# A change to a kernel

A Trainium2 kernel in Tile for eight cores. Each change is traced through the code before it is run; then its result is given, and at the end why.

## The inputs

From the reference program:

~~~python
D_MODEL = 1024
BATCH = 1
SEQ = 256
DEPTH = 2
HEAD_DIM = 64
A_HEADS = 4
MOBA_BLOCK = 256
MOBA_TOPK = 3
MOBA_Q_CHUNK = 128
B_HEADS = 8
B_KV_HEADS = 2
WINDOW = 128
C_HEADS = 4
SB_Q_BLOCK = 128
MEM_LEN = 256
X_HEADS = 4
X_HEAD_DIM = 128
D_FF = 2816
N_EXPERTS = 8
TOP_K = 2
D_FF_EXPERT = 3584
ROPE_THETA = 10000.0
EPS = 1e-6
N_BRANCH = 3
A_W = A_HEADS * HEAD_DIM
B_QW = B_HEADS * HEAD_DIM
B_KVW = B_KV_HEADS * HEAD_DIM
C_W = C_HEADS * HEAD_DIM
X_W = X_HEADS * X_HEAD_DIM
IN_W = 3 * A_W + B_QW + 2 * B_KVW + 3 * C_W + N_BRANCH * D_MODEL
N_DENSE = (DEPTH + 1) // 2
N_MOE = DEPTH // 2
kernel_name = "hybrid_moba_swa_stickbreak_gated_moe"
F32 = jnp.float32
_drawn_inputs = setup_float32
def setup_float32(seed: int = 0) -> dict:
    key = jax.random.key(0)
    ks = jax.random.split(key, 24)
    def w(k, shape, fan_in):
        return jax.random.normal(k, shape, F32) * (fan_in ** -0.5)
    def gain(k, shape):
        return 1.0 + 0.02 * jax.random.normal(k, shape, F32)
    return {
        "x": jax.random.normal(ks[0], (BATCH, SEQ, D_MODEL), F32),
        "mem": jax.random.normal(ks[1], (BATCH, MEM_LEN, D_MODEL), F32),
        "norm_mix": gain(ks[2], (DEPTH, D_MODEL)),
        "w_in": w(ks[3], (DEPTH, D_MODEL, IN_W), D_MODEL),
        "w_proj_a": w(ks[4], (DEPTH, A_W, D_MODEL), A_W),
        "w_proj_b": w(ks[5], (DEPTH, B_QW, D_MODEL), B_QW),
        "w_proj_c": w(ks[6], (DEPTH, C_W, D_MODEL), C_W),
        "w_mix_out": w(ks[7], (DEPTH, D_MODEL, D_MODEL), D_MODEL),
        "sinks": 0.5 * jax.random.normal(ks[8], (DEPTH, B_HEADS), F32),
        "norm_cross": gain(ks[9], (DEPTH, D_MODEL)),
        "norm_mem": gain(ks[10], (DEPTH, D_MODEL)),
        "w_xq": w(ks[11], (DEPTH, D_MODEL, X_W), D_MODEL),
        "w_xkv": w(ks[12], (DEPTH, D_MODEL, 2 * X_W), D_MODEL),
        "w_xo": w(ks[13], (DEPTH, X_W, D_MODEL), X_W),
        "norm_ffn": gain(ks[14], (DEPTH, D_MODEL)),
        "ffn_gate": w(ks[15], (N_DENSE, D_MODEL, D_FF), D_MODEL),
        "ffn_up": w(ks[16], (N_DENSE, D_MODEL, D_FF), D_MODEL),
        "ffn_down": w(ks[17], (N_DENSE, D_FF, D_MODEL), D_FF),
        "moe_router": w(ks[18], (N_MOE, D_MODEL, N_EXPERTS), D_MODEL),
        "moe_gate": w(ks[19], (N_MOE, N_EXPERTS, D_MODEL, D_FF_EXPERT), D_MODEL),
        "moe_up": w(ks[20], (N_MOE, N_EXPERTS, D_MODEL, D_FF_EXPERT), D_MODEL),
        "moe_down": w(ks[21], (N_MOE, N_EXPERTS, D_FF_EXPERT, D_MODEL), D_FF_EXPERT),
        "final_norm": gain(ks[22], (D_MODEL,)),
    }
def setup_float32(seed=0):
    import zlib
    import numpy as np
    out = dict(_drawn_inputs(seed))
    spreads = {}
    factors = {'sinks': 4.112,
     'norm_cross': 4.447,
     'norm_mem': 2.782,
     'final_norm': 7.996,
     'norm_ffn': 2.719}
    for name, (base, spread) in spreads.items():
        noise = np.random.default_rng([zlib.crc32(name.encode()), seed]).standard_normal(out[name].shape)
        drawn = base * np.exp(spread * noise) if base else spread * noise
        out[name] = jnp.asarray(drawn.astype(out[name].dtype))
    for name, factor in factors.items():
        out[name] = (out[name] * factor).astype(out[name].dtype)
    return out
def setup_inputs():
    return {k: jnp.asarray(v).astype(jnp.bfloat16) for k, v in setup_float32(0).items()}
~~~

## The kernel

This version passes the check below. Parts that the changes do not touch are left out, as marked.

~~~python
import numpy as np
import concourse.bass as bass
from concourse import mybir
BF = mybir.dt.bfloat16
F32 = mybir.dt.float32
F16 = mybir.dt.float16
ACT = mybir.ActivationFunctionType
OP = mybir.AluOpType
AX = mybir.AxisListType
GROUPS = [list(range(8))]
EPS = 1e-6
NEG = -1e30
def input_shard_spec():
    c8 = ("core_a", "core_b", "hbm")
    return {
        "x": (None, c8, None),
        "ffn_gate": (None, None, c8),
        "ffn_up": (None, None, c8),
        "ffn_down": (None, c8, None),
        "moe_gate": (None, c8, None, None),
        "moe_up": (None, c8, None, None),
        "moe_down": (None, c8, None, None),
    }
def make_consts():
# ... lines 25 to 29 left out
    inv = 10000.0 ** (-np.arange(half, dtype=np.float32) / half)
    ang = np.arange(256, dtype=np.float32)[:, None] * inv[None, :].astype(np.float32)
    cos, sin = np.cos(ang).T, np.sin(ang).T
    rows = np.arange(128)
    ctab = cos[rows % 32, :].astype(np.float32)
    sgn = np.where((rows % 64) < 32, 1.0, -1.0)[:, None].astype(np.float32)
    stab = sin[rows % 32, :].astype(np.float32) * sgn
    qs = np.where(rows < 64, 0.125, 1.0)[:, None].astype(np.float32)
    rope = np.concatenate([ctab * qs, stab * qs], axis=1)
    q = np.arange(128)[:, None]
    k = np.arange(256)[None, :]
    masks = np.zeros((2, 128, 512), np.float32)
    for h in range(2):
# ... lines 43 to 45 left out
    mb = np.zeros((128, 386), np.float32)
    k1 = np.arange(128)[None, :]
    mb[:, 0:128] = np.where(k1 <= q, 0.0, NEG)
    rel = (128 + q) - k
    mb[:, 129:385] = np.where((rel >= 0) & (rel < 128), 0.0, NEG)
    return ident, perm, rope, masks, mb
def kernel(tc, ins, outs):
# ... lines 53 to 58 left out
    moec = np.zeros((32, 256), np.float16)
    moec[:, 0:32] = np.arange(32)[:, None] < np.arange(32)[None, :]
    moec[np.arange(32), 32 + 96 + np.arange(32)] = 1.0
    d_moe = nc.inline_tensor(moec, name="c_moe")
    d_mb = nc.inline_tensor(mb.astype(ml_dtypes.bfloat16), name="c_mb")
    V, S, G, PE, SP = nc.vector, nc.scalar, nc.gpsimd, nc.tensor, nc.sync
# ... lines 65 to 74 left out
    with ExitStack() as es:
        cp = es.enter_context(tc.sbuf_pool(name="cp", bufs=1))
        wp = es.enter_context(tc.sbuf_pool(name="wp", bufs=1))
        ap = es.enter_context(tc.sbuf_pool(name="ap", bufs=1))
# ... lines 79 to 81 left out
        def ps(name="ps", bank=None):
            if bank is None:
                bank = banks[turn[0] % len(banks)]
                turn[0] += 1
            return pp.tile([128, 512], F32, name=name, tag="b%d" % bank)
        def wt_(shape, name, offset):
            return wp.tile(shape, BF, name=name, tag=name, offset=offset)
        loads = []
        depth = [3]
        def wdma(out, in_):
            i = SP.dma_start(out=out, in_=in_)
            if len(loads) >= depth[0]:
                tc.add_manual_dep(i.ins, loads[-depth[0]].ins.name, mybir.DependencyInfo(mybir.DependencyClass.Sync, mybir.DependencyReason.DATA), reason="bounded queue")
            loads.append(i)
        def job(f, *a):
            f(*a)
        x_tok = ap.tile([32, 1024], BF, name="x_tok", tag="mm")
        SP.dma_start(out=x_tok[:], in_=ins["x"][0])
        ip = cp.tile([128, 256], F16, name="ip")
        nc.scalar.dma_start(out=ip[:], in_=d_ip[:])
        rp = cp.tile([128, 2, 256], F32, name="rp")
        mbt = [cp.tile([128, 386], BF, name="mb%d" % l) for l in range(2)]
        I16, PERM = ip[:, 0:128], ip[:, 128:256]
        A = nc.scalar
        mem_tok = ap.tile([128, 2, 1024], BF, name="mem_tok", tag="hp")
        SP.dma_start(out=mem_tok[:], in_=ins["mem"][0].rearrange("(m p) d -> p m d", p=128))
        grow = cp.tile([72, 128], BF, name="grow")
# ... lines 109 to 111 left out
        W = {}
        def alloc_layer(l):
            W["qkv", l] = wt_([128, 8, 9, 64], "wqkv%d" % l, 0)
            W["gate", l] = wt_([128, 8, 384], "wgate%d" % l, 9216)
            W["proj", l] = wt_([128, 8, 1024], "wproj%d" % l, 16384)
            W["mix", l] = wt_([128, 8, 1024], "wmix%d" % l, 32768)
            W["xq", l] = wt_([128, 8, 512], "wxq%d" % l, 49152)
            W["wo", l] = wt_([128, 4, 1024], "wo%d" % l, 57344)
            W["xkv", l] = wt_([128, 8, 2, 128], "wxkv%d" % l, 65536)
        def q_qkv(l, order):
            w = ins["w_in"][l].rearrange("(k p) n -> p k n", p=128)
            offs = [0 + sp_h2 * 64, 256 + sp_h2 * 64, 768 + sp_pid * 64, 1280 + sp_h4 * 64,
                    1536 + sp_h2 * 64, 1792 + sp_h2 * 64, 512 + sp_h2 * 64, 1408 + sp_h4 * 64,
                    2048 + sp_h2 * 64]
            for j in order:
                job(lambda j=j: wdma(W["qkv", l][:, :, j, :], w[:, :, bass.ds(offs[j], 64)]))
        def q_gate(l):
            w = ins["w_in"][l].rearrange("(k p) n -> p k n", p=128)
            for h in range(4):
                job(lambda h=h: wdma(W["gate", l][:, 2 * h:2 * h + 2], w[:, 2 * h:2 * h + 2, bass.ds(2304 + sp_pid * 384, 384)]))
        COLS = tuple(slice(256 * i, 256 * i + 256) for i in range(4))
        def q_rows(key, l, src, k0, kn, step):
            v = src.rearrange("(k p) n -> p k n", p=128)
            for k in range(0, kn, step):
                wdma(W[key, l][:, k0 + k:k0 + k + step, :], v[:, k:k + step, :])
        def q_cols(tile_, src, k0, kn):
            v = src.rearrange("(k p) n -> p k n", p=128)
            for c in COLS:
                wdma(tile_[:, k0:k0 + kn, c], v[:, 0:kn, c])
        def q_proja(l):
            q_rows("proj", l, ins["w_proj_a"][l], 0, 2, 1)
        def q_projcb(l):
            q_rows("proj", l, ins["w_proj_c"][l], 6, 2, 1)
            q_cols(W["proj", l], ins["w_proj_b"][l], 2, 4)
        def q_mix(l):
            for h in range(2):
                q_cols(W["mix", l], ins["w_mix_out"][l][512 * h:512 * h + 512], 4 * h, 4)
        def q_k332(tile_, v):
            for k, n in ((0, 3), (3, 3), (6, 2)):
                wdma(tile_[:, k:k + n], v[:, k:k + n])
        def q_xq(l):
            q_k332(W["xq", l], ins["w_xq"][l].rearrange("(k p) n -> p k n", p=128))
        def q_wo(l):
            q_cols(W["wo", l], ins["w_xo"][l], 0, 4)
        def q_xkv(l, halves=(0, 1)):
            src = ins["w_xkv"][l].rearrange("(k p) n -> p k n", p=128)
            for i in halves:
                wdma(W["xkv", l][:, :, i, :], src[:, :, bass.ds(512 * i + sp_h2 * 128, 128)])
        alloc_layer(0)
        mk = cp.tile([128, 512], BF, name="mk")
# ... lines 162 to 183 left out
        wr = cp.tile([128, 8, 8], BF, name="wr")
# ... lines 185 to 187 left out
        def moe_alloc(i):
            c, w = i // 3, i % 3
            mw[i] = wt_([128, 4, 1024] if w == 2 else [128, 8, 512], "mw%d" % i, spots[i % 15])
        def q_moe(i):
            c, w = i // 3, i % 3
            cs = slice(c * 512, (c + 1) * 512)
            if w == 2:
                src = ins["moe_down"][0, 0, cs, :].rearrange("(k p) n -> p k n", p=128)
                last = (slice(0, 512), slice(512, 768), slice(768, 1024))
                for c in last if i == 20 else (slice(0, 384), slice(384, 768), slice(768, 1024)):
                    wdma(mw[i][:, :, c], src[:, :, c])
            else:
                src = ins[("moe_gate", "moe_up")[w]][0, 0, :, cs].rearrange("(k p) n -> p k n", p=128)
                q_k332(mw[i], src)
        tri = cp.tile([32, 32], F16, name="tri")
        SP.dma_start(out=tri[:], in_=d_moe[:, 0:32])
        shift = cp.tile([32, 224], F16, name="shift")
        SP.dma_start(out=shift[:], in_=d_moe[:, 32:256])
        iota = cp.tile([128, 256], F32, name="iota")
        G.iota(iota[:], pattern=[[1, 256]], base=0, channel_multiplier=0, allow_small_or_imprecise_dtypes=True)
        islot = cp.tile([128, 2], F32, name="islot")
        G.iota(islot[:], pattern=[[128, 2]], base=0, channel_multiplier=1, allow_small_or_imprecise_dtypes=True)
        ones = cp.tile([128, 128], BF, name="ones")
        V.memset(ones[:], 1.0)
        ones32 = cp.tile([128, 128], F32, name="ones32")
        V.memset(ones32[:], 1.0)
        id4 = cp.tile([32, 128], F32, name="id4")
        for j in range(4):
            V.tensor_copy(id4[:, 32 * j:32 * j + 32], ip[0:32, 0:32])
        ones16 = cp.tile([128, 128], F16, name="ones16")
        V.memset(ones16[:], 1.0)
        pw = cp.tile([128, 32], F32, name="pw")
        G.memset(pw[:], -0.5)
        obuf = cp.tile([128, 8, 2, 32], F16, name="obuf")
        G.memset(obuf[:], 0.0)
        cbuf = cp.tile([128, 8, 32], F16, name="cbuf")
        G.memset(cbuf[:], 0.0)
        pgn = ps("pgn")
        PE.matmul(pgn[:, 0:72], grow[:], I16[0:72, 0:72], start=True, stop=True)
        gn = cp.tile([128, 9, 8], F32, name="gn")
        V.tensor_copy(gn[:].rearrange("p a b -> p (a b)"), pgn[:, 0:72])
        gains = {nm: gn[:, 2 * i:2 * i + 2, :] for i, nm in enumerate(("norm_mix", "norm_cross", "norm_mem", "norm_ffn"))}
        gfin = gn[:, 8, :]
        def exchange(dst, src, **pat):
            with tc.collective(replica_groups=GROUPS, shared_outs=[dst], sems=1) as cc:
                (r,) = cc.sems
                inc = cc.remote_dma_broadcast_einops(dst, src, remote_sem=r, **pat)
                cc.wait_inc(r, inc, acquire=[dst])
        def exchanges(*xs):
            with tc.collective(replica_groups=GROUPS, shared_outs=[x[0] for x in xs], sems=len(xs)) as cc:
                incs = [cc.remote_dma_broadcast_einops(d, s_, remote_sem=r, **pat) for (d, s_, pat), r in zip(xs, cc.sems)]
                for (d, _, _), r, i in zip(xs, cc.sems, incs):
                    cc.wait_inc(r, i, acquire=[d])
        GATHER = dict(repeat="R p f -> S p R f")
        A2A = dict(rearrange="R p S f -> S p R f")
        def allgather(dst, src):
            exchange(dst, src, repeat="R p f -> S p R f")
        def alltoall(dst, src):
            exchange(dst, src, rearrange="R p S f -> S p R f")
        def square(xt, tag):
            sq = ap.tile([128, 8, 32], BF, name="sq" + tag, tag="sq")
            S.activation(sq[:], xt, ACT.Square)
            return sq
        def rstd_from(sq, tag, mul=1.0):
            p = ps()
            for k in range(8):
                PE.matmul(p[0:32, 0:1], sq[:, k, :], ones[:, 0:1], start=(k == 0), stop=(k == 7))
            v = ap.tile([32, 1], F32, name="v" + tag, tag="v")
            V.tensor_scalar(v[:], p[0:32, 0:1], mul / 1024, mul * EPS, OP.mult, OP.add)
            r = ap.tile([32, 1], F32, name="r" + tag, tag="r")
            G.tensor_tensor(r[:], v[:], pw[0:32, 0:1], OP.pow)
            def finish():
                dg = ap.tile([32, 32], F32, name="rd" + tag, tag="rd")
                V.tensor_scalar(dg[:], I16[0:32, 0:32], r[:], None, OP.mult)
                p2 = ps()
                PE.matmul(p2[:, 0:32], ones32[0:32, :], dg[:], start=True, stop=True)
                return p2[:, 0:32]
            return r, finish
        begun = {}
        def norm_start(tag, g, dt=F32):
            sq = ap.tile([128, 8, 32], BF, name="sq" + tag, tag="sq")
            xg = ap.tile([128, 8, 32], dt, name="xg" + tag, tag="xg")
            begun[tag] = sq, xg
            def each(x, ks):
                S.activation(sq[:, ks], x, ACT.Square)
                V.tensor_tensor(xg[:, ks], x, g[:, ks].unsqueeze(2).to_broadcast(list(x.shape)), OP.mult)
            return each
        def norm(xt, g, tag):
            if tag not in begun:
                norm_start(tag, g)(xt, slice(0, 8))
            sq, xg = begun[tag]
            warm(8)
            fin = rstd_from(sq, tag)[1]
            warm(11)
            hs = h_tiles(tag)
            scale_h(hs, xg, fin())
            return hs
        def warm(n):
            p = ps("warm")
            for _ in range(n):
                PE.matmul(p[:, 0:128], I16, I16, start=True, stop=True)
        def gather_h(hs, tag, *more):
            halls = [ap.tile([128, 8, 4, 32], F16, name="hall%s%d" % (tag, i), tag="hall%d" % i) for i in range(2)]
            exchanges(*[(halls[i][:].rearrange("p r k t -> p r (k t)"), flat(hs[i]), GATHER) for i in range(2)], *more)
            return halls
        def h_tiles(tag):
            return [ap.tile([128, 4, 32], F16, name="h%s%d" % (tag, i), tag="h%d" % i) for i in range(2)]
        def scale_h(hs, xg, r):
            for i in range(2):
                V.tensor_tensor(hs[i][:], xg[:, 4 * i:4 * i + 4], r.unsqueeze(1).to_broadcast([128, 4, 32]), OP.mult)
        def h_at(halls, k):
            return halls[k // 4][:, :, k % 4, :]
        def repack(halls, tag):
            hp = ap.tile([128, 8, 256], F16, name="hp" + tag, tag="hp")
            for i in range(2):
                V.tensor_copy(hp[:, 4 * i:4 * i + 4, :].rearrange("p k (r t) -> p k r t", t=32), halls[i][:].rearrange("p r k t -> p k r t"))
            return hp
        def transpose_in(tok, tag):
            p = ps()
            for k in range(8):
                PE.matmul(p[:, k * 32:(k + 1) * 32], tok[:, k * 128:(k + 1) * 128], I16[0:32, 0:32], start=True, stop=True)
            t = cp.tile([128, 8, 32], F32, name="xT" + tag, tag="xres", bufs=2)
            V.tensor_copy(t[:].rearrange("p k t -> p (k t)"), p[:, 0:256])
            return t
        def flat(t):
            return t[:].rearrange("p a b -> p (a b)")
# ... lines 314 to 316 left out
        def mem_transpose():
            mT = cp.tile([128, 8, 256], BF, name="mT")
            for k2 in range(4):
                p = ps("pmT")
                for i in range(2):
                    for m in range(2):
                        PE.matmul(p[:, i * 256 + m * 128:i * 256 + (m + 1) * 128], mem_tok[:, m, (k2 * 2 + i) * 128:(k2 * 2 + i + 1) * 128], I16, start=True, stop=True)
                S.copy(mT[:, k2 * 2:k2 * 2 + 2, :].rearrange("p a b -> p (a b)"), p[:, 0:512])
            mem["T"] = mT
        def mem_stat():
            msq = ap.tile([128, 1024], BF, name="msq", tag="send0")
            rv = ap.tile([128, 2], F32, name="rvm", tag="rvm")
            for m in range(2):
                S.activation(msq[:], mem_tok[:, m, :], ACT.Square, accum_out=rv[:, m:m + 1])
            V.tensor_scalar(rv[:], rv[:], 1.0 / 1024, EPS, OP.mult, OP.add)
            rmem = cp.tile([128, 258], F32, name="rmem")
            G.tensor_tensor(rmem[:, 256:258], rv[:], pw[:, 0:2], OP.pow)
            mem["r"] = rmem
        def mem_row():
            rmem = mem["r"]
            rdg = ap.tile([128, 2, 128], F32, name="rdg", tag="th")
            pmr = ps("pmr")
            for m in range(2):
                V.tensor_scalar(rdg[:, m, :], I16, rmem[:, 256 + m:257 + m], None, OP.mult)
                PE.matmul(pmr[:, m * 128:(m + 1) * 128], ones32[:], rdg[:, m, :], start=True, stop=True)
            V.tensor_copy(rmem[:, 0:256], pmr[:, 0:256])
        def mem_hi(l):
            mem["hi"] = ap.tile([128, 8, 256], BF, name="mhi%d" % l, tag="mhi")
            for k in range(8):
                S.activation(mem["hi"][:, k], mem["T"][:, k], ACT.Copy, scale=gains["norm_mem"][:, l, k:k + 1])
        def mem_lo(l):
            mem["lo"] = ap.tile([128, 8, 256], BF, name="mlo%d" % l, tag="mlo")
            for k in range(8):
                V.scalar_tensor_tensor(mem["lo"][:, k], mem["T"][:, k], gains["norm_mem"][:, l, k:k + 1], mem["hi"][:, k], OP.mult, OP.subtract)
        def mem_split(l):
            mem_hi(l)
            mem_lo(l)
        def mem_mm(l):
            wkv = W["xkv", l]
            rmem = mem["r"]
            mhi, mlo = mem["hi"], mem["lo"]
            p = ps()
            for i, z in enumerate((mhi, mlo)):
                for k in range(8):
                    PE.matmul(p[:, 0:256], wkv[:, k, 0, :], z[:, k, :], start=(i == 0 and k == 0), stop=(i == 1 and k == 7))
            mem["pk"] = p
        def mem_kx(l):
            mem["kx"] = cp.tile([128, 256], F32, name="kx%d" % l)
            V.tensor_tensor(mem["kx"][:], mem["pk"][:, 0:256], mem["r"][:, 0:256], OP.mult)
        def mem_vx(l, ms=(0, 1)):
            wkv = W["xkv", l]
            rmem = mem["r"]
            mhi, mlo = mem["hi"], mem["lo"]
            if 0 in ms:
                kv[l] = cp.tile([128, 2, 128], F16, name="vx%d" % l)
            p2 = ps()
            for m in ms:
                for i, z in enumerate((mhi, mlo)):
                    for k in range(8):
                        PE.matmul(p2[:, m * 128:(m + 1) * 128], z[:, k, m * 128:(m + 1) * 128], wkv[:, k, 1, :], start=(i == 0 and k == 0), stop=(i == 1 and k == 7))
                S.activation(kv[l][:, m, :], p2[:, m * 128:(m + 1) * 128], ACT.Copy, scale=rmem[:, 256 + m:257 + m])
        def split_gain(xt, g, tag):
            xg = ap.tile([128, 8, 32], F32, name="xs" + tag, tag="xg")
            V.tensor_tensor(xg[:], xt[:], g.unsqueeze(2).to_broadcast([128, 8, 32]), OP.mult)
            hi = ap.tile([128, 8, 32], BF, name="xhi" + tag, tag="xhi")
            S.copy(hi[:], xg[:])
            lo = ap.tile([128, 8, 32], BF, name="xlo" + tag, tag="xlo")
            V.tensor_tensor(lo[:], xg[:], hi[:], OP.subtract)
            return xg, hi, lo
        dm = cp.tile([128, 1], F32, name="dm")
        def dummy(f, src):
            S.activation(dm[0:src.shape[0]], src, f)
        def softmax_T(p, lo, hi, keytiles, tag, bank, scale=1.0):
            n = hi - lo
            nm = ap.tile([128, 1], F32, name="nm" + tag, tag="nm" + tag)
            V.tensor_reduce(nm[:], p[:, lo:hi], AX.X, OP.max, negate=True)
            e = ap.tile([128, n], F16, name="e" + tag, tag="e" + tag)
            sm = ap.tile([128, 1], F32, name="sm" + tag, tag="sm" + tag)
            S.activation(e[:], p[:, lo:hi], ACT.Exp, bias=nm[:], scale=1.0, accum_out=sm[:])
            rv = ap.tile([128, 1], F32, name="rv" + tag, tag="rv" + tag)
            V.reciprocal(rv[:], sm[:])
            dg = ap.tile([128, 128], F16, name="dg" + tag, tag="dg" + tag)
            V.tensor_scalar(dg[:], I16, rv[:], None, OP.mult)
            for i in range(keytiles):
                PE.matmul(bank[:, i * 128:(i + 1) * 128], e[:, i * 128:(i + 1) * 128], dg[:], start=True, stop=True)
            return dg
        def mixer(l, hall, xt):
            wqkv, wgate = W["qkv", l], W["gate", l]
            def hT(k):
                return h_at(hall, k)
            def qk(j, name):
                p = ps(name)
                for k in range(8):
                    PE.matmul(p[:, 0:256], wqkv[:, k, j:j + 2, :], hT(k), start=(k == 0), stop=(k == 7))
                return p
            qA = ap.tile([64, 128], F16, name="qA", tag="qA")
            kA = ap.tile([64, 256], F16, name="kA", tag="kA")
            qB = ap.tile([64, 256], F16, name="qB", tag="qB")
            kB = ap.tile([64, 256], F16, name="kB", tag="kB")
            qC = ap.tile([64, 128], F16, name="qC", tag="qC")
            kC = ap.tile([64, 256], F16, name="kC", tag="kC")
            vv = ap.tile([128, 2, 192], F16, name="vv", tag="vv")
            gsend = ap.tile([128, 8, 3, 32], F16, name="gsend", tag="gsend")
            pT = ap.tile([128, 7, 128], F16, name="pT", tag="pT")
            sc = ap.tile([128, 257], F32, name="sc", tag="sc")
            tgs = {}
            def gate_mm(j):
                p = ps("pg")
                for k in range(8):
                    PE.matmul(p[:, 0:256], wgate[:, k, j * 128:(j + 1) * 128], hT(k), start=(k == 0), stop=(k == 7))
                tgs[j] = p
            def gate_act(j):
                p = tgs[j]
                tgs[j] = ap.tile([128, 256], F32, name="tg", tag="tg", bufs=2)
                S.activation(tgs[j][:], p[:, 0:256], ACT.Tanh, scale=0.5)
            def gate_out(j):
                V.tensor_scalar(gsend[:, :, j, :], tgs[j][:].rearrange("p (s t) -> p s t", t=32), 0.5, 0.5, OP.mult, OP.add)
            def rope_cs(p, tag):
                cs = ap.tile([128, 2, 256], F16, name="cs" + tag, tag="cs" + tag)
                V.tensor_tensor(cs[:, 0, :], p[:, 0:256], rp[:, 0, :], OP.mult)
                V.tensor_tensor(cs[:, 1, :], p[:, 0:256], rp[:, 1, :], OP.mult)
                return cs
            def rope_mm(cs, tag):
                p2 = ps("rope" + tag)
                PE.matmul(p2[:, 0:256], I16, cs[:, 0, :], start=True, stop=False)
                PE.matmul(p2[:, 0:256], PERM, cs[:, 1, :], start=False, stop=True)
                return p2
            LB, LA, LC = ps("LB", 5), ps("LA", 6), ps("LC", 7)
            banks[:] = [0, 1, 2, 3, 4]
            turn[0] = 0
            def mask_mm():
                PE.matmul(LC[:, 0:256], I16, mk[:, 256:512], start=True, stop=False)
                PE.matmul(LB[:, 0:386], I16, mbt[l][:], start=True, stop=False)
                PE.matmul(LA[:, 0:256], I16, mk[:, 0:256], start=True, stop=False)
            V.memset(sc[:, 256:257], 1.0)
            if l == 1:
# ... lines 453 to 465 left out
            th = ap.tile([128, 256], F32, name="th", tag="th")
            S.activation(th[:], LC[:, 0:256], ACT.Tanh, scale=0.5)
            rB = rope_mm(csB, "B")
            S.copy(kB[:], rB[64:128, 0:256])
            S.copy(qB[:], rB[0:64, 0:256])
            pv = ps("pv")
            def v_mm(m):
                for k in range(8):
                    PE.matmul(pv[:, m * 192:(m + 1) * 192], hp[:, k, m * 128:(m + 1) * 128], wqkv[:, k, 6:9, :], start=(k == 0), stop=(k == 7))
            v_mm(0)
            kp = ap.tile([128, 256], F32, name="kp", tag="kp")
            V.tensor_scalar(kp[:], th[:], -0.5, 0.5, OP.mult, OP.add)
            rA = rope_mm(csA, "A")
            S.copy(kA[:], rA[64:128, 0:256])
# ... lines 480 to 484 left out
            def sm_max(t):
                L, lo, hi = parts[t]
                nm[t] = ap.tile([128, 1], F32, name="nm" + t, tag="nm" + t)
                V.tensor_reduce(nm[t][:], L[:, lo:hi], AX.X, OP.max, negate=True)
            def sm_exp(t):
                L, lo, hi = parts[t]
                e[t] = ap.tile([128, hi - lo], F16, name="e" + t, tag="e" + t)
                sm[t] = ap.tile([128, 1], F32, name="sm" + t, tag="sm" + t)
                S.activation(e[t][:], L[:, lo:hi], ACT.Exp, bias=nm[t][:], scale=1.0, accum_out=sm[t][:])
            def sm_diag(t):
                rv = ap.tile([128, 1], F32, name="rv" + t, tag="rv" + t)
                V.reciprocal(rv[:], sm[t][:])
                dg[t] = ap.tile([128, 128], F16, name="dg" + t, tag="dg" + t)
                V.tensor_scalar(dg[t][:], I16, rv[:], None, OP.mult)
# ... lines 499 to 514 left out
            wC = ap.tile([128, 256], F16, name="wC", tag="wC")
# ... lines 516 to 542 left out
            orec = ap.tile([128, 8, 2, 32], F16, name="orec", tag="orec")
            banks[:] = [5, 6, 7, 0, 1, 2, 3, 4]
            turn[0] = 0
            grec = ap.tile([128, 24, 32], F16, name="grec", tag="grec")
# ... lines 547 to 550 left out
            ac = ap.tile([128, 2, 2, 32], F16, name="ac", tag="ac")
            bt = ap.tile([128, 4, 32], F16, name="bt", tag="bt")
            o4 = orec[:].rearrange("p (kt r) j t -> p kt r j t", r=4)
            for kt in range(2):
                i = V.tensor_tensor(ac[0:64, kt], o4[0:64, kt, 0], o4[0:64, kt, 1], OP.add)
                V.tensor_tensor(ac[64:128, kt], o4[0:64, kt, 2], o4[0:64, kt, 3], OP.add)
            o2 = orec[:].rearrange("p (kt r) j t -> p kt r j t", r=2)
            S.copy(bt[0:64], o2[64:128, :, 0, 0, :])
# ... lines 559 to 563 left out
            mm = [ap.tile([128, 256], F16, name="mm%d" % i, tag="mm%d" % i) for i in range(4)]
            m16 = ap.tile([128, 8, 32], F16, name="m16", tag="m16")
            for br, rhs, k0, kn in ((0, lambda k: ac[:, k, 0, :], 0, 2), (2, lambda k: ac[:, k, 1, :], 6, 2), (1, lambda k: bt[:, k, :], 2, 4)):
# ... lines 567 to 570 left out
                if br == 2:
                    V.tensor_tensor(mm[3][:], mm[0][:], mm[2][:], OP.add)
            V.tensor_tensor(flat(m16), mm[1][:], mm[3][:], OP.add)
            wmix = W["mix", l]
            pm = ps("pm")
# ... lines 576 to 578 left out
            xn = cp.tile([128, 8, 32], F32, name="xm%d" % l, tag="xres", bufs=2)
            V.tensor_tensor(flat(xn), flat(xt), pm[:, 0:256], OP.add)
            return xn
        def cross(l, xt):
# ... lines 583 to 587 left out
            _, hi, lo = split_gain(xt, gains["norm_cross"][:, l, :], "c%d" % l)
            rt_c, finish = rstd_from(sq, "c%d" % l, 128.0)
            p = ps("pq")
            for i, z in enumerate((hi, lo)):
                for j in range(4):
                    for k in range(8):
                        PE.matmul(p[:, j * 32:(j + 1) * 32], wq[:, k, j * 128:(j + 1) * 128], z[:, k, :], start=(i == j == k == 0), stop=(i == 1 and k == 7), skip_group_check=True)
                if i == 0:
                    r = finish()
            rb = ap.tile([128, 32], F32, name="rb", tag="rb")
            V.tensor_copy(rb[:], r)
            qs = ap.tile([128, 4, 2, 32], F32, name="qs", tag="qs")
            V.tensor_tensor(qs[:], p[:, 0:128].rearrange("p (h t) -> p h t", h=4).unsqueeze(2).to_broadcast([128, 4, 2, 32]),
                            rb[:].unsqueeze(1).unsqueeze(1).to_broadcast([128, 4, 2, 32]), OP.mult)
            qr = ap.tile([128, 8, 32], F32, name="qr", tag="qr")
            alltoall(qr[:], qs[:].rearrange("p h r t -> p (h r) t"))
# ... lines 604 to 607 left out
            qx = ap.tile([128, 128], F32, name="qx", tag="qx")
            i = V.tensor_copy(qx[:].rearrange("p (r t) -> p r t", t=32), qr[:, bass.ds(v_half * 4, 4), :])
            hook("qr", l, i)
            L = ps("Lx")
# ... lines 612 to 617 left out
            pxT = ap.tile([128, 2, 128], F16, name="pxT", tag="pxT")
# ... lines 619 to 623 left out
            crec = ap.tile([128, 8, 32], F16, name="crec", tag="crec")
            alltoall(crec[:], cbuf[:])
            co = ap.tile([128, 4, 32], F16, name="co", tag="co")
            c2 = crec[:].rearrange("p (h r) t -> p h r t", r=2)
            i = V.tensor_tensor(co[:], c2[:, :, 0, :], c2[:, :, 1, :], OP.add)
            hook("crec", l, i)
            wo = W["wo", l]
# ... lines 631 to 634 left out
            xn = cp.tile([128, 8, 32], F32, name="xc%d" % l, tag="xres", bufs=2)
            V.tensor_tensor(flat(xn), flat(xt), pm[:, 0:256], OP.add)
            return xn
        def reduce_add(sends, xt, name, each):
            recs = [ap.tile([128, 8, 128], F16, name="rec%s%d" % (name, i), tag="rec%d" % i) for i in range(2)]
# ... lines 640 to 646 left out
            xn = cp.tile([128, 8, 32], F32, name=name, tag="xres", bufs=2)
            for i in range(2):
                p = ps("pr")
                for r in range(8):
                    PE.matmul(p[:, 0:128], I16, recs[i][:, r, :], start=(r == 0), stop=(r == 7))
                V.tensor_tensor(xn[:, 4 * i:4 * i + 4].rearrange("p a b -> p (a b)"), xt[:, 4 * i:4 * i + 4].rearrange("p a b -> p (a b)"), p[:, 0:128], OP.add)
                each(xn[:, 4 * i:4 * i + 4], slice(4 * i, 4 * i + 4))
            return xn
        def send_tiles(tag):
            return [ap.tile([128, 8, 4, 32], F16, name="send%s%d" % (tag, i), tag="send%d" % i) for i in range(2)]
        def ffn(xt):
# ... lines 658 to 660 left out
            hid = ap.tile([128, 3, 256], F16, name="hid", tag="mm")
            for f in range(3):
                n = 128 if f < 2 else 96
                p = ps("pf")
                for u in range(2):
                    for k in range(8):
# ... lines 667 to 669 left out
                sl = ap.tile([128, 256], F32, name="sl", tag="tg", bufs=2)
# ... lines 671 to 675 left out
            def fdown(f, js):
                n = 128 if f < 2 else 96
                for j in js:
                    PE.matmul(pd[j // 2][:, (j % 2) * 256:(j % 2) * 256 + 256], wfd[0:n, f, j * 128:(j + 1) * 128], hid[0:n, f, :],
                              start=(f == 0 and j % 2 == 0), stop=(f == 2), skip_group_check=True)
            fdown(0, range(8))
            fdown(1, range(8))
# ... lines 683 to 691 left out
        def moe(xt):
            pf = [ps("pf%d" % i, bank=i) for i in range(3)]
            banks[:] = [3, 4, 5, 6, 7]
            turn[0] = 0
            sq = square(xt[:], "f1")
            xg, hi, lo = split_gain(xt, gains["norm_ffn"][:, 1, :], "f1")
            rt2, finish = rstd_from(sq, "f1")
            pr = ps("prt")
            for i, z in enumerate((hi, lo)):
                for k in range(8):
                    PE.matmul(pr[0:32, 0:8], z[:, k, :], wr[:, k, :], start=(i == 0 and k == 0), stop=(i == 1 and k == 7))
            r = finish()
            hf = h_tiles("f1")
            scale_h(hf, xg, r)
            lg = ap.tile([32, 8], F32, name="lg", tag="lg")
            V.tensor_copy(lg[:], pr[0:32, 0:8])
            mx = ap.tile([32, 8], F32, name="mx", tag="mx")
            V.max(mx[:], lg[:])
            df = ap.tile([32, 1], F32, name="df", tag="df")
            V.tensor_scalar(df[:], mx[:, 0:1], mx[:, 1:2], rt2[:], OP.subtract, OP.mult)
            th = ap.tile([32, 1], F32, name="th2", tag="th2")
            S.activation(th[:], df[:], ACT.Tanh, scale=0.5)
            is1 = ap.tile([32, 8], F32, name="is1", tag="is1")
            V.tensor_scalar(is1[:], lg[:], mx[:, 0:1], -0.5, OP.is_ge, OP.add)
            V.tensor_scalar(is1[:], is1[:], th[:], 0.5, OP.mult, OP.add)
            wt = ap.tile([32, 8], F32, name="wt", tag="wt")
            V.scalar_tensor_tensor(wt[:], lg[:], mx[:, 1:2], is1[:], OP.is_ge, OP.mult)
            wrec = ap.tile([32, 8], F32, name="wrec", tag="wrec")
            dummy(ACT.Silu, th[:])
            fa = gather_h(hf, "f1", (wrec[:].unsqueeze(2), wt[:].unsqueeze(2), A2A))
            for i in range(3):
                if i == 2:
                    S.activation(pf[i][:], rp[:].rearrange("p a n -> p (a n)"), ACT.Copy, scale=0.0)
                else:
                    V.memset(pf[i][:], 0.0)
            warm(20)
            acc = [ps("acc%d" % i, bank=4 + i) for i in range(4)]
            hp = repack(fa, "f1")
            htok = ap.tile([128, 2, 1024], BF, name="htok", tag="mhi")
            banks[:] = [3]
            def tok_major(m):
                for q in range(2):
                    p = acc[2 * m + q]
                    for k in range(4):
                        PE.matmul(p[:, k * 128:(k + 1) * 128], hp[:, 4 * q + k, m * 128:(m + 1) * 128], I16, start=True, stop=True)
                    S.copy(htok[:, m, q * 512:(q + 1) * 512], p[:])
            tok_major(0)
            sel = ap.tile([32, 8], F32, name="sel", tag="sel")
            V.tensor_scalar(sel[:], wrec[:], 0.0, None, OP.is_gt)
            cum = ap.tile([32, 8], F32, name="cum", tag="cum")
            V.tensor_tensor_scan(cum[:], sel[:], sel[:], 0.0, OP.add, OP.bypass)
            tot = ap.tile([32, 1], F16, name="tot", tag="tot")
            V.tensor_copy(tot[:], cum[:, 7:8])
# ... lines 745 to 748 left out
            nt = ap.tile([1, 1], mybir.dt.int32, name="nt", tag="nt")
            V.tensor_scalar(nt[:], pc[0:1, 4:5], 1.0, None, OP.max)
            off = ap.tile([32, 8], F32, name="off", tag="off")
            V.scalar_tensor_tensor(off[:], sel[:], -999.0, cum[:], OP.mult, OP.add)
            pos = ap.tile([32, 8], F16, name="pos", tag="pos")
            V.tensor_scalar(pos[:], off[:], pc[0:32, 0:1], 998.0, OP.add, OP.add)
            for r in range(4):
                PE.matmul(pc[:, 8:10], shift[:, 96 - 32 * r:224 - 32 * r], pos[:, r:r + 5:4], start=(r == 0), stop=(r == 3))
# ... lines 757 to 764 left out
            psl = ap.tile([128, 2], F32, name="psl", tag="psl")
            V.tensor_copy(psl[:], pc[:, 8:10])
            P = ap.tile([128, 2, 256], BF, name="P", tag="th")
            for m in range(2):
                V.tensor_scalar(P[:, m, :], iota[:], psl[:, m:m + 1], None, OP.is_equal)
            nw = ap.tile([1, 1], mybir.dt.int32, name="nw", tag="nw")
            V.tensor_scalar(nw[:], nt[:], 128, 255, OP.is_gt, OP.mult)
            V.tensor_scalar(nw[:], nw[:], 1, None, OP.add)
            def sh(a):
                return a.shape_from_register(sreg)
            def narrow(t, q):
                dst, src = t[:, 2 * q:2 * q + 2, :], acc[q][:].rearrange("p (a b) -> p a b", a=2)
                if q % 2:
                    S.activation(dst.shape_from_register(areg), src.shape_from_register(areg), ACT.Copy)
                else:
                    V.tensor_copy(dst.shape_from_register(vreg), src.shape_from_register(vreg))
            X = ap.tile([128, 8, 256], BF, name="X", tag="mlo")
            for q in range(4):
                for i in range(2):
                    k = 2 * q + i
                    for m in range(2):
                        PE.matmul(sh(acc[q][:, i * 256:(i + 1) * 256]), htok[:, m, k * 128:(k + 1) * 128], sh(P[:, m, :]),
                                  start=(i == m == 0), stop=(i == m == 1), skip_group_check=True)
                narrow(X, q)
            def spread(v, name):
                d = ap.tile([32, 8, 32], F16, name="d" + name, tag="d" + name)
                V.tensor_tensor(d[:], I16[0:32, 0:32].unsqueeze(1).to_broadcast([32, 8, 32]), v[:].unsqueeze(2).to_broadcast([32, 8, 32]), OP.mult)
                yield
                p = ps("p" + name)
                PE.matmul(p[:, 0:256], ones16[0:32, :], d[:], start=True, stop=True)
                t = ap.tile([128, 256], F32, name=name, tag={"wb": "qs", "pb": "qr"}[name])
                S.copy(t[:], p[:, 0:256])
                yield t
            PT = ap.tile([128, 2, 256], BF, name="PT", tag="pT")
            wsl = ap.tile([128, 2], F32, name="wsl", tag="wsl")
            hids = {}
            def up(c, f):
                if f == 0:
                    hids[c] = ap.tile([128, 4, 256], BF, name="hidm", tag="hidm", bufs=2)
                p = pf[(4 * c + f) % 3]
                for ui in range(2):
                    for k in range(8):
                        PE.matmul(sh(p[:, ui * 256:(ui + 1) * 256]), mw[3 * c + ui][:, k, f * 128:(f + 1) * 128], sh(X[:, k, :]), start=(k == 0), stop=(k == 7))
                sl = ap.tile([128, 256], F32, name="sl", tag="tg", bufs=2)
                S.activation(sl[:], p[:, 0:256], ACT.Silu)
                V.tensor_tensor(hids[c][:, f, :], sl[:], p[:, 256:512], OP.mult)
            def down(c, f):
                for j in range(8):
                    PE.matmul(sh(acc[j // 2][:, (j % 2) * 256:(j % 2) * 256 + 256]), mw[3 * c + 2][:, f, j * 128:(j + 1) * 128], sh(hids[c][:, f, :]),
                              start=(c == 0 and f == 0 and j % 2 == 0), stop=(c == 5 and f == 3), skip_group_check=True)
            def turn_y():
                for q in range(2):
                    for m in range(2):
                        for k in range(4):
                            PE.matmul(tk[m][q][:, k * 128:(k + 1) * 128], y[:, 4 * q + k, m * 128:(m + 1) * 128], I16, start=(k == 0), stop=False, skip_group_check=True)
            def down_last(c):
                q, o = c // 512, c % 512
                for f in range(4):
                    PE.matmul(tk[0][q][:, o:o + 256], hids[6][:, f, 0:128], mw[20][:, f, c:c + 256], start=False, stop=(f == 3), skip_group_check=True)
            def down_upper(c):
                q, o = c // 512, c % 512
                for f in range(4):
                    PE.matmul(tk[1][q][:, o:o + 256].shape_from_register(wreg), hids[6][:, f, 128:256],
                              mw[20][:, f, c:c + 256].shape_from_register(wreg), start=False, stop=(f == 3), skip_group_check=True)
            def up_last():
                hids[6] = ap.tile([128, 4, 256], BF, name="hidm", tag="hidm", bufs=2)
                sl6 = [ap.tile([128, 2, 256], F32, name="sl6", tag="hall%d" % i) for i in range(2)]
                for f in range(4):
                    for k in range(8):
                        PE.matmul(sh(pf[f][:, 0:256]), mw[18][:, k, f * 128:(f + 1) * 128], sh(X[:, k, :]), start=(k == 0), stop=(k == 7))
                    S.activation(sl6[f // 2][:, f % 2], pf[f][:, 0:256], ACT.Silu)
                    if f < 2:
                        down(5, 2 + f)
                    if f == 1:
                        for q in range(4):
                            narrow(y, q)
                turn_y()
                for k in range(8):
                    for f in range(4):
                        PE.matmul(sh(pf[f][:, 256:512]), mw[19][:, k, f * 128:(f + 1) * 128], sh(X[:, k, :]), start=(k == 0), stop=(k == 7))
                for m in (slice(0, 128), slice(128, 256)):
                    for f in range(4):
                        V.tensor_tensor(hids[6][:, f, m], sl6[f // 2][:, f % 2, m], pf[f][:, 256:512][:, m], OP.mult)
            for F in range(26):
                if F < 24:
# ... lines 850 to 855 left out
                if F == 2:
                    w = PE.value_load(nw[0:1, 0:1], min_val=1, max_val=256)
                    PE.move_shape([wreg], [((1, w),)])
                    y = ap.tile([128, 8, 256], F16, name="y", tag="hp")
                    G.memset(y[:], 0.0)
                    yt = ap.tile([128, 2, 1024], F16, name="yt", tag="mhi")
                    G.memset(yt[:, 1, :], 0.0)
                    S.move_shape([swreg], [((1, S.value_load(nw[0:1, 0:1], min_val=1, max_val=256)),)])
                if F in (5, 7):
                    sp = spread(*((wrec, "wb") if F == 5 else (pos, "pb")))
                    next(sp)
                if F == 6:
                    wb = next(sp)
                if F == 8:
                    pb = next(sp)
                if F in (9, 11):
                    q = (F - 9) // 2
                    V.tensor_scalar(PT[:, q, :], pb[:], islot[:, q:q + 1], None, OP.is_equal)
                if F in (10, 12):
                    q = (F - 10) // 2
                    pw_ = ap.tile([128, 256], F32, name="ptw", tag="ptw")
                    V.scalar_tensor_tensor(pw_[:], pb[:], islot[:, q:q + 1], wb[:], OP.is_equal, OP.mult)
                    V.reduce_sum(wsl[:, q:q + 1], pw_[:], axis=AX.X)
                if F == 14:
                    pf.append(ps("pf3", bank=3))
                    V.memset(pf[3][:], 0.0)
                if 2 <= F < 24:
                    down((F - 2) // 4, (F - 2) % 4)
                    if F % 4 == 1 and F // 4 * 3 - 1 + 15 < 21:
                        moe_alloc(F // 4 * 3 - 1 + 15)
                        q_moe(F // 4 * 3 - 1 + 15)
            tk = [[acc[0], acc[2]], [acc[1], acc[3]]]
            up_last()
            banks[:] = [0, 1, 2, 3]
            turn[0] = 0
            send = send_tiles("m")
            def back(c):
                q, o = c // 512, c % 512
                V.tensor_scalar(yt[:, 0, c:c + 256], tk[0][q][:, o:o + 256], wsl[:, 0:1], None, OP.mult)
                S.activation(yt[:, 1, c:c + 256].shape_from_register(swreg), tk[1][q][:, o:o + 256].shape_from_register(swreg), ACT.Copy, scale=wsl[:, 1:2])
            def scatter(jj):
                p = ps("psc")
                for i in range(2):
                    j = 2 * jj + i
                    o = p[:, i * 256:(i + 1) * 256]
                    PE.matmul(o, yt[:, 0, j * 128:(j + 1) * 128], PT[:, 0, :], start=True, stop=False, skip_group_check=True)
                    PE.matmul(o.shape_from_register(wreg), yt[:, 1, j * 128:(j + 1) * 128], PT[:, 1, :].shape_from_register(wreg), start=False, stop=True, skip_group_check=True)
                for i in range(2):
                    dst = send[jj // 2][:, :, jj % 2 * 2 + i, :]
                    src = p[:, i * 256:(i + 1) * 256].rearrange("p (s t) -> p s t", t=32)
                    if i:
                        S.copy(dst, src)
                    else:
                        V.tensor_copy(dst, src)
            down_last(0)
            down_last(256)
            down_upper(0)
            down_upper(256)
            back(0)
            back(256)
            down_last(512)
            down_upper(512)
            back(512)
            scatter(0)
            down_last(768)
            down_upper(768)
            back(768)
            scatter(1)
            scatter(2)
            scatter(3)
            banks[:] = list(range(8))
            return reduce_add(send, xt, "xf1", norm_start("fin", gfin, BF))
        x0 = transpose_in(x_tok, "x")
        h = h_tiles("m0")
        sq0 = square(x0[:], "m0")
        xg0 = ap.tile([128, 8, 32], F32, name="xgm0", tag="xg")
        V.tensor_tensor(xg0[:], x0[:], gains["norm_mix"][:, 0, :].unsqueeze(2).to_broadcast([128, 8, 32]), OP.mult)
        _, fin0 = rstd_from(sq0, "m0")
        mem_transpose()
        r0 = fin0()
# ... lines 936 to 938 left out
        def moes(*ids):
            for i in ids:
                depth[0] = 3 if i < 12 else 6
                moe_alloc(i)
                q_moe(i)
        def hook(name, l, inst):
            pass
# ... lines 946 to 958 left out
        q_wo(1)
        moes(2, 3, 4)
        xt = ffn(xt)
        moes(5, 6)
        h1 = norm(xt[:], gains["norm_mix"][:, 1, :], "m1")
        hall1 = gather_h(h1, "m1")
        xt = mixer(1, hall1, xt)
        moes(7, 8, 9, 10, 11, 12)
        xt = cross(1, xt)
        moes(13, 14)
        xt = moe(xt)
        sqf, xgf = begun["fin"]
        rf, _ = rstd_from(sqf, "fin")
        p = ps("pout")
        for k in range(8):
            j, i = k // 2, k % 2
            PE.matmul(p[32 * j:32 * j + 32, i * 128:(i + 1) * 128], xgf[:, k, :], I16, start=True, stop=True, tile_position=(0, 32 * j))
        p4 = ps("pr4")
        PE.matmul(p4[:, 0:1], id4[:], rf[:], start=True, stop=True)
        r4 = ap.tile([128, 1], F32, name="r4", tag="r4")
        V.tensor_copy(r4[:], p4[:, 0:1])
        ob = ap.tile([128, 256], BF, name="ob", tag="xhi")
        V.tensor_scalar(ob[:], p[:, 0:256], r4[:], None, OP.mult)
        oall = ap.tile([128, 8, 256], BF, name="oall", tag="hp")
        allgather(oall[:], ob[:])
        for j in range(4):
            (SP, nc.scalar)[j % 2].dma_start(out=outs[0][0].rearrange("(r t) (j d) -> j t r d", r=8, j=4)[j], in_=oall[32 * j:32 * j + 32])
~~~

## The check

Each version is built for the chip and then run in the instruction-level simulator with its race detector on. The run must end, and the outputs must be finite and agree with the reference within bounds. A version can fail by a data race, a semaphore race, a deadlock, NaN or inf, wrong values, a read of memory that it has not written, or a refusal by the build. The simulator fills memory that was never written with NaN and refuses most reads of bytes that still belong to an earlier tile. Tile gives a tile its slot at its first write; tiles of one tag take their slots in the order in which the code first writes them, while other ready work may be reordered; a deadlock over slots is found when the kernel is built.

## Change 1, to the kernel above

~~~diff
--- before.py
+++ after.py
@@ -216,6 +216,8 @@
             V.tensor_copy(id4[:, 32 * j:32 * j + 32], ip[0:32, 0:32])
         ones16 = cp.tile([128, 128], F16, name="ones16")
         V.memset(ones16[:], 1.0)
+        zt = cp.tile([128, 128], F16, name="zt")
+        G.memset(zt[:], 0.0)
         pw = cp.tile([128, 32], F32, name="pw")
         G.memset(pw[:], -0.5)
         obuf = cp.tile([128, 8, 2, 32], F16, name="obuf")
@@ -826,11 +828,16 @@
                 for f in range(4):
                     PE.matmul(tk[1][q][:, o:o + 256].shape_from_register(wreg), hids[6][:, f, 128:256],
                               mw[20][:, f, c:c + 256].shape_from_register(wreg), start=False, stop=(f == 3), skip_group_check=True)
+            def zwarm(n):
+                for _ in range(n):
+                    PE.matmul(pf[3][:, 0:128], zt[:], I16, start=True, stop=True)
             def up_last():
                 hids[6] = ap.tile([128, 4, 256], BF, name="hidm", tag="hidm", bufs=2)
                 sl6 = [ap.tile([128, 2, 256], F32, name="sl6", tag="hall%d" % i) for i in range(2)]
                 for f in range(4):
                     for k in range(8):
+                        if f == 0 and k in (0, 3, 6):
+                            zwarm(9)
                         PE.matmul(sh(pf[f][:, 0:256]), mw[18][:, k, f * 128:(f + 1) * 128], sh(X[:, k, :]), start=(k == 0), stop=(k == 7))
                     S.activation(sl6[f // 2][:, f % 2], pf[f][:, 0:256], ACT.Silu)
                     if f < 2:
@@ -889,9 +896,12 @@
             banks[:] = [0, 1, 2, 3]
             turn[0] = 0
             send = send_tiles("m")
-            def back(c):
+            def back(c, dve, act):
                 q, o = c // 512, c % 512
-                V.tensor_scalar(yt[:, 0, c:c + 256], tk[0][q][:, o:o + 256], wsl[:, 0:1], None, OP.mult)
+                if dve:
+                    V.tensor_scalar(yt[:, 0, c:c + dve], tk[0][q][:, o:o + dve], wsl[:, 0:1], None, OP.mult)
+                if act:
+                    S.activation(yt[:, 0, c + dve:c + dve + act], tk[0][q][:, o + dve:o + dve + act], ACT.Copy, scale=wsl[:, 0:1])
                 S.activation(yt[:, 1, c:c + 256].shape_from_register(swreg), tk[1][q][:, o:o + 256].shape_from_register(swreg), ACT.Copy, scale=wsl[:, 1:2])
             def scatter(jj):
                 p = ps("psc")
@@ -911,16 +921,16 @@
             down_last(256)
             down_upper(0)
             down_upper(256)
-            back(0)
-            back(256)
+            back(0, 256, 0)
+            back(256, 0, 256)
             down_last(512)
             down_upper(512)
-            back(512)
+            back(512, 128, 128)
             scatter(0)
+            scatter(1)
             down_last(768)
             down_upper(768)
-            back(768)
-            scatter(1)
+            back(768, 128, 128)
             scatter(2)
             scatter(3)
             banks[:] = list(range(8))
@@ -968,17 +978,20 @@
         moes(13, 14)
         xt = moe(xt)
         sqf, xgf = begun["fin"]
-        rf, _ = rstd_from(sqf, "fin")
+        pq = ps("psf")
+        for k in range(8):
+            PE.matmul(pq[:, 0:1], sqf[:, k, :].unsqueeze(1).to_broadcast([128, 4, 32]), ones[:, 0:1], start=(k == 0), stop=(k == 7))
         p = ps("pout")
         for k in range(8):
             j, i = k // 2, k % 2
             PE.matmul(p[32 * j:32 * j + 32, i * 128:(i + 1) * 128], xgf[:, k, :], I16, start=True, stop=True, tile_position=(0, 32 * j))
-        p4 = ps("pr4")
-        PE.matmul(p4[:, 0:1], id4[:], rf[:], start=True, stop=True)
-        r4 = ap.tile([128, 1], F32, name="r4", tag="r4")
-        V.tensor_copy(r4[:], p4[:, 0:1])
+        vf = ap.tile([128, 1], F32, name="vfin", tag="v")
+        V.tensor_scalar(vf[:], pq[:, 0:1], 1.0 / 1024, EPS, OP.mult, OP.add)
+        rf = ap.tile([128, 1], F32, name="rfin", tag="r")
+        G.tensor_tensor(rf[:], vf[:], pw[:, 0:1], OP.pow)
         ob = ap.tile([128, 256], BF, name="ob", tag="xhi")
-        V.tensor_scalar(ob[:], p[:, 0:256], r4[:], None, OP.mult)
+        V.tensor_scalar(ob[:, 0:128], p[:, 0:128], rf[:], None, OP.mult)
+        S.activation(ob[:, 128:256], p[:, 128:256], ACT.Copy, scale=rf[:])
         oall = ap.tile([128, 8, 256], BF, name="oall", tag="hp")
         allgather(oall[:], ob[:])
         for j in range(4):
~~~

### Trace

1. Hunks, in order.
 (a) `zt = cp.tile([128, 128], F16, name="zt")`, zeroed by GpSimd: 256 bytes per partition in `cp`, own tag.
 (b) `zwarm(n)`: PE matmuls `zt` x `I16` into `pf[3][:, 0:128]` (bank 3), called with 9 at `f == 0`, k = 0, 3, 6 in `up_last`.
 (c) `back(c, dve, act)`: splits the `yt[:, 0]` write between VectorE and ScalarE; reads `tk[0][q]` (PSUM) and `wsl[:, 0:1]`.
 (d) Calls become (0,256,0), (256,0,256), (512,128,128), (768,128,128); `scatter(1)` moves ahead of `down_last(768)`.
 (e) The tail: `rstd_from(sqf, "fin")` and the `id4` matmul go. A 128-row sum `pq` with a broadcast stationary operand comes in, then `vf` (tag "v"), `rf` (tag "r"), and `ob` is split between VectorE and ScalarE.

2. Hunk (a). Is `zt` written before it is read? `G.memset(zt[:], 0.0)` covers all 128x128 elements and the only reader is `zwarm`, so Tile draws the GpSimd to PE wait. GpSimd touches SBUF only. The growth is 256 bytes; the allocations in the omitted lines prevent a full sum, so space stays a small unknown.

3. Hunk (b): does `pf[3]` exist, and is it finite? `pf` has three entries until `if F == 14:` appends `ps("pf3", bank=3)` and `V.memset(pf[3][:], 0.0)`. `up_last()` runs after the F loop, so index 3 is there. Earlier tenants of tag b3 include the `spread` tiles; `spread` for "pb" ends with `next(sp)` at F = 8. `up` uses `pf[(4 * c + f) % 3]`, thus only 0, 1, 2. Nothing else is in `pf[3]` when `zwarm` begins.

4. Does `zwarm` spoil an open accumulation? At f = 0 the open group is `pf[0][:, 0:256]`: k = 0 has start=True, k = 7 has stop. The 27 dummy matmuls write bank 3 with start=True. By the Trainium skill's PSUM page a first matmul clears the bits of the bank that contains its output and only that bank, on the quadrants written. Bank 0 keeps its bits, and k = 3 and k = 6 still add. In bank 3 no group is open. At f = 3, k = 0 the matmul into `sh(pf[3][:, 0:256])` has start=True and overwrites its columns.

5. What of columns beyond the register width in `pf[3]`? They must stay finite, since Silu reads all of 0:256. The dummies write 0 x identity = 0 into 0:128; columns 128:512 keep the memset zeros. The bytes are what they were, so `S.activation(sl6[1][:, 1], pf[3][:, 0:256], ...)` reads the same numbers. The identity holds ones and zeros, so no NaN arises. Operands are both F16, the output is F32 in PSUM with 128 columns: legal.

6. Ordering around `zwarm`: DVE memset of bank 3 to PE write is a cross-engine pair on one tile, for which Tile makes the wait. PE to PE on that tile keeps queue order, and all use the full array from partition 0, so no two row tiles meet in the bank.

7. Hunk (c), by hand.
 - c = 0: q = 0, o = 0; VectorE writes `yt[:, 0, 0:256]` from `tk[0][0][:, 0:256]`; act = 0, so no ScalarE part.
 - c = 256: q = 0, o = 256; dve = 0, so ScalarE writes 256:512 from `tk[0][0][:, 256:512]`.
 - c = 512: q = 1, o = 0; VectorE 512:640 from 0:128, ScalarE 640:768 from 128:256.
 - c = 768: q = 1, o = 256; VectorE 768:896 from 256:384, ScalarE 896:1024 from 384:512.
 Together 0:1024 is written once, without a gap or an overlap.

8. Is the new ScalarE form right? Copy with `scale=wsl[:, 0:1]` gives scale times input, a [128,1] F32 pointer; PSUM read and SBUF write are open to ScalarE. `wsl[:, 0:1]` was written by `V.reduce_sum` at F = 10. Could ScalarE and VectorE hit bank `tk[0][1]` in the same cycle? The Trainium skill says such a pair raises a collision, reads against reads included. Here both go through one Tile tensor, whose bank-overlap tracking serialises any same-bank pair of two engines. The same tracking holds `down_last(768)`'s write of 256:512 in that bank against the readers of 0:256.

9. Hunk (d): does `scatter(1)` read anything not yet written? jj = 1 gives j = 2 and 3: `yt[:, 0, 256:512]` and `yt[:, 1, 256:512]`. Both come from `back(256, 0, 256)`, issued before; the row 1 columns past the register width hold the memset zeros. `scatter(2)` reads 512:768 after `back(512)`, and `scatter(3)` reads 768:1024 after `back(768)`. PSUM tiles: `turn[0] = 0` over [0,1,2,3], so scatters take b0, b1, b2, b3 in the same order as before; each `pf` tile's last readers are the `hids[6]` multiplies, ahead in code.

10. Could the move close a wait cycle? PE at `scatter(1)` waits for `back(256)`, which waits for `down_last(256)` and `down_upper(256)`; those precede it on PE. Then `down_last(768)` needs only `hids[6]`, `mw[20]` and the readers in `back(512)`, which need earlier PE work. No cycle appears.

11. Hunk (e), the sum. `sqf[:, k, :]` is [128,32]; unsqueezed and broadcast it is [128,4,32], a stationary operand of 128 columns with steps (0, 1). Column 32j+t is token t. With `ones[:, 0:1]` as moving operand, `pq[32j+t, 0]` sums squares of token t over 128 partitions, and k = 0..7 makes 1024 features. Is that operand legal? The partition dimension is intact, later dims are element steps, and a two-free-dim stationary AP is already used as `wqkv[:, k, j:j+2, :]`, though that one happens to be contiguous. The skill's FWL limit names a column step between -1,023 and 1,024; it does not say how a zero-step outer dim is split into chunks. This is the least certain operand.

12. Scale and shape. `vf` = `pq` /1024 + EPS on [128,1]; `pw[:, 0:1]` is 128 rows of -0.5; pow gives 1/sqrt. The former `mul` default was 1.0, so the constants agree. `id4` replicated `rf[t]` to row 32j+t, exactly what broadcast now gives. Tags "v" and "r" are shared with [32,1] tiles; 4 bytes per partition either way. `id4` is left unread, harmless.

13. `ob`: VectorE writes 0:128 and ScalarE 128:256 from `p`, whose eight quadrant-by-half matmuls cover 128 x 256. Bank sharing is again serialised. `allgather(oall[:], ob[:])` follows both writers. `pq` and `p` take successive banks of eight; `pr4` is simply absent, and no `ps` call comes after. The removed waits (PE on `rf`, DVE on `p4`) had no other user; `rf` is now waited on by both consumers.

14. cross, ffn, make_consts, reduce_add and softmax_T are partly left out; none is altered.

15. No fault was found. The riskiest new access is the broadcast stationary read of `sqf`; its access pattern, `.unsqueeze(1).to_broadcast([128, 4, 32])`, keeps dim 0 and gives 128 columns, which closes it for values. The remaining doubt is a build refusal of that operand or of 256 more SBUF bytes. The forecast is that the version passes.

Verdict before the run: it passes the check (chance of passing: 85 in 100).

### Result

The version was refused by the build.

~~~text
AssertionError: matmul: the stationary operand (lhsT) lowers to [[256, 128], [0, 4], [1, 32]], which must be a [K, M] pattern with exactly one free dimension (got 3 dims including the partition dim); slice or rearrange lhsT so its free dims merge (the compiler back end: "RHS AP can only have one free dimension")
~~~

## Trying a fix

Step 11 of the trace named this operand as the least certain one. The message is about `sqf[:, k, :].unsqueeze(1).to_broadcast([128, 4, 32])`: 256 is the row of 8 x 32 elements over 128 partitions, and [0, 4] cannot merge with [1, 32], since merging needs an outer step of 32, as `wqkv[:, k, j:j+2, :]` has. A repair has to fill 128 rows from one-free-dimension operands; four column tiles, as in `pout`, do so without a copy or SBUF.

~~~diff
--- before.py
+++ after.py
@@ -980,6 +980,7 @@
         sqf, xgf = begun["fin"]
         pq = ps("psf")
-        for k in range(8):
-            PE.matmul(pq[:, 0:1], sqf[:, k, :].unsqueeze(1).to_broadcast([128, 4, 32]), ones[:, 0:1], start=(k == 0), stop=(k == 7))
+        for j in range(4):
+            for k in range(8):
+                PE.matmul(pq[32 * j:32 * j + 32, 0:1], sqf[:, k, :], ones[:, 0:1], start=(k == 0), stop=(k == 7), tile_position=(0, 32 * j))
         p = ps("pout")
         for k in range(8):
~~~

Each stationary operand is now a plain [128, 32] slice, and 4 x 8 matmuls fill all 128 rows of `pq[:, 0:1]`. Each quadrant's group of eight closes before the next opens, so no start flag spoils a partial sum, and all use one row tile. The tile position is the form that `pout` already uses. What remains is a refusal that this one hid, such as the 256 bytes of `zt`; that seems unlikely. Chance of passing: 88 in 100.

The patched version was refused by the build.

~~~text
ValueError: Not enough space for pool "ap" with 62.3125 kb per partition, max_allocated=0 in MemoryType.SB. There was 62.15625 kb per partition left
Pool allocated at kernel.py:78
~~~

### A second try, on top of the first

The run shows that the operand fault is gone and that a space fault which it hid now appears. Pool `ap` needs 62.3125 kb per partition and 62.15625 kb is left, so 0.15625 kb, that is 160 bytes, is missing. The line that set it off is `zt = cp.tile([128, 128], F16, name="zt")`: 128 x 2 = 256 bytes of `cp`. The dropped `r4` tile gives `ap` back only one padded slot of 32 bytes, so the growth is 224 bytes and the old margin was 64. A repair has to free at least 160 bytes. `id4`, [32, 128] in F32, holds 128 x 4 = 512 bytes on every partition, and the change removed its only printed reader, the `pr4` matmul. Dropping the tile and its four copies keeps `zt` and the dummy matmuls as intended.

~~~diff
--- before.py
+++ after.py
@@ -212,7 +212,4 @@
         ones32 = cp.tile([128, 128], F32, name="ones32")
         V.memset(ones32[:], 1.0)
-        id4 = cp.tile([32, 128], F32, name="id4")
-        for j in range(4):
-            V.tensor_copy(id4[:, 32 * j:32 * j + 32], ip[0:32, 0:32])
         ones16 = cp.tile([128, 128], F16, name="ones16")
         V.memset(ones16[:], 1.0)
~~~

Without `id4` the pool `cp` shrinks by 512 bytes, so `ap` has 62.65625 kb against 62.3125 kb needed: 352 bytes remain. No printed line reads `id4` now, and a reader in a left-out line is unlikely, because its removal would then be a name error. The scale `rf` of the tail comes from `pq`, not from `id4`. The first run of the simulator on this version could still show a fault that the two refusals hid; the trace found none. Chance of passing: 89 in 100.

The patched version passed the check.

The run confirms both repairs together for the check; the patched version was not run on a chip. The patch cures both refusals. It gives up the single matmul per k (32 now stand for 8) and the unread `id4`. Try 1's "an outer step of 32, as `wqkv[:, k, j:j+2, :]` has" is wrong: that step is 64, over an inner count of 64. Try 2 assumed no left-out reader of `id4`. Its reason, a name error on removal, only says how such a reader would show, not that one is unlikely; the build bears the assumption out.

## Why change 1 failed

The rule that decides the first refusal comes from its message: a stationary operand must be a [K, M] pattern with exactly one free dimension, once the dimensions that can merge have merged. Before the change `rstd_from` met it with the plain slice `sq[:, k, :]`, and the copies over the four row groups were made afterwards, by the `id4` matmul.

The second refusal rests on another rule, also from its message: the tiles of a pool must fit in the bytes per partition that the earlier pools leave. The constants in `cp` therefore count against `ap`, whether or not anything reads them. Before the change the total fitted. The build stopped before any program existed.

On a chip. The build refuses this version, so no program exists and nothing reaches a chip.

The trace in hindsight. Step 11 went wrong. It excused the operand with "a two-free-dim stationary AP is already used as `wqkv[:, k, j:j+2, :]`, though that one happens to be contiguous". That contiguity is the whole difference: `W["qkv", l]` ends in `9, 64`, so its two free dimensions merge into one of 128. The precedent supported nothing for a step of 0.

Step 15 then held that keeping dim 0 and having 128 columns "closes it for values", which says nothing of whether the operand is legal. It did keep "a build refusal of that operand or of 256 more SBUF bytes" as a doubt, and each half of that doubt came true, yet it forecast a pass. The same tail showed a safer form, `tile_position=(0, 32 * j)` in the "pout" loop.

Step 2 called the space "a small unknown", and step 12 called the unread `id4` "harmless". Those two belonged together: the change added a constant to a nearly full memory and left a larger dead one beside it. The left-out allocations prevented a full sum, but the dead tile could be seen and removed.

Step 14 also errs, without effect on the result: it lists `softmax_T` as partly left out, but that function is printed whole. Step 4 names only the group in `pf[0]` as open. The groups in `acc[0]` to `acc[3]` are open too, since `down(5, 2)` and `down(5, 3)` are still to come. They lie in banks 4 to 7, so the dummy matmuls in bank 3 leave them alone, and its conclusion stands. Step 7's count of the `back` columns holds.

To carry over. When a change gives a matmul a broadcast or sliced stationary operand, write its [step, count] list and test that each outer step equals inner step times inner count, leaving out dimensions of count 1: where one does not, the free dimensions do not merge. A precedent counts only if its free dimensions merge by the same arithmetic. When a change adds a constant tile, look for the one that it leaves unread, since a dead tile still takes its bytes.
